# A change to a kernel

A Trainium2 kernel in Tile for eight cores. Each change is traced through the code before it is run; then its result is given, and at the end why.

## The inputs

From the reference program:

~~~python
D_MODEL = 1024
BATCH = 1
SEQ = 1024
DEPTH = 1
EXPAND = 2
D_MIX = EXPAND * D_MODEL
HEAD_DIM = 64
D_SSD = D_MIX // 2
D_SB = D_MIX - D_SSD
N_SSD_HEADS = D_SSD // HEAD_DIM
N_SB_HEADS = D_SB // HEAD_DIM
SSD_GROUPS = 2
SSD_STATE = 128
CONV_WIDTH = 4
D_CONV = D_SSD + 2 * SSD_GROUPS * SSD_STATE
SSD_CHUNK = 128
SB_BLOCK = 128
D_FF = -(-8 * D_MODEL // (3 * 256)) * 256
N_MOD = 6
EPS = 1e-6
IN_SPLITS = [int(s) for s in np.cumsum([D_SSD, D_CONV, N_SSD_HEADS, D_SB, D_SB])]
D_IN_PROJ = IN_SPLITS[-1] + D_SB
kernel_name = "hymba_ssd_stickbreaking_adaln_block"
_drawn_inputs = setup_float32
def setup_float32(seed: int = 0) -> dict:
    key = jax.random.key(0)
    ks = jax.random.split(key, 24)
    f32 = jnp.float32
    nrm = lambda k, shape, s: jax.random.normal(k, shape, f32) * s
    dt0 = jnp.exp(jax.random.uniform(ks[8], (DEPTH, N_SSD_HEADS), f32,
                                     float(np.log(1e-3)), float(np.log(1e-1))))
    dt_bias = dt0 + jnp.log(-jnp.expm1(-dt0))
    return {
        "x": nrm(ks[0], (BATCH, SEQ, D_MODEL), 1.0),
        "c": nrm(ks[1], (BATCH, D_MODEL), 1.0),
        "w_ada": nrm(ks[2], (DEPTH, D_MODEL, N_MOD * D_MODEL), 0.5 * D_MODEL ** -0.5),
        "b_ada": nrm(ks[3], (DEPTH, N_MOD * D_MODEL), 0.01),
        "norm1_w": 1.0 + nrm(ks[4], (DEPTH, D_MODEL), 0.02),
        "w_in": nrm(ks[5], (DEPTH, D_MODEL, D_IN_PROJ), D_MODEL ** -0.5),
        "conv_w": nrm(ks[6], (DEPTH, CONV_WIDTH, D_CONV), CONV_WIDTH ** -0.5),
        "conv_b": nrm(ks[7], (DEPTH, D_CONV), 0.01),
        "dt_bias": dt_bias,
        "a_log": jnp.log(jax.random.uniform(ks[9], (DEPTH, N_SSD_HEADS), f32, 1.0, 16.0)),
        "d_skip": 1.0 + nrm(ks[10], (DEPTH, N_SSD_HEADS), 0.02),
        "ssd_norm_w": 1.0 + nrm(ks[11], (DEPTH, D_SSD), 0.02),
        "q_norm_w": 1.0 + nrm(ks[12], (DEPTH, HEAD_DIM), 0.02),
        "k_norm_w": 1.0 + nrm(ks[13], (DEPTH, HEAD_DIM), 0.02),
        "w_out": nrm(ks[14], (DEPTH, D_MIX, D_MODEL), D_MIX ** -0.5),
        "norm2_w": 1.0 + nrm(ks[15], (DEPTH, D_MODEL), 0.02),
        "w_gate": nrm(ks[16], (DEPTH, D_MODEL, D_FF), D_MODEL ** -0.5),
        "w_up": nrm(ks[17], (DEPTH, D_MODEL, D_FF), D_MODEL ** -0.5),
        "w_down": nrm(ks[18], (DEPTH, D_FF, D_MODEL), D_FF ** -0.5),
    }
def setup_float32(seed=0):
    import zlib
    import numpy as np
    out = dict(_drawn_inputs(seed))
    spreads = {}
    factors = {'b_ada': 4.602,
     'norm1_w': 8.0,
     'conv_b': 47.218,
     'd_skip': 64.0,
     'ssd_norm_w': 24.376,
     'q_norm_w': 8.0,
     'k_norm_w': 8.0,
     'norm2_w': 8.0}
    for name, (base, spread) in spreads.items():
        noise = np.random.default_rng([zlib.crc32(name.encode()), seed]).standard_normal(out[name].shape)
        drawn = base * np.exp(spread * noise) if base else spread * noise
        out[name] = __import__('jax').numpy.asarray(drawn.astype(out[name].dtype))
    for name, factor in factors.items():
        out[name] = (out[name] * factor).astype(out[name].dtype)
    return out
def setup_inputs():
    return {k: jnp.asarray(v).astype(jnp.bfloat16) for k, v in setup_float32(0).items()}
~~~

## The kernel

This version passes the check below.

~~~python
from concourse import mybir
import concourse.bass as bass
import contextlib
F = mybir.dt.float32
B = mybir.dt.bfloat16
A = mybir.ActivationFunctionType
O = mybir.AluOpType
AX = mybir.AxisListType
RG = [list(range(8))]
MESH = ("core_a", "core_b", "hbm")
EPS = 1e-6
def input_shard_spec():
    return {
        "c": (None, MESH),
        "w_ada": (None, MESH, None),
        "dt_bias": (None, MESH),
        "a_log": (None, MESH),
        "d_skip": (None, MESH),
    }
def rev(ap):
    (ps, pn), (s, n) = ap.ap
    return bass.AP(ap.tensor, ap.offset + s * (n - 1), [[ps, pn], [-s, n]])
def kernel(tc, ins, outs):
    nc = tc.nc
    out = outs[0]
    sy, ac, ve, gp, pe = nc.sync, nc.scalar, nc.vector, nc.gpsimd, nc.tensor
    x = ins["x"][0]
    w_in = ins["w_in"][0]
    w_ada = ins["w_ada"][0]
    hs = lambda half: slice(half * 512, (half + 1) * 512)
    NOSYNC = mybir.DependencyInfo(mybir.DependencyClass.NoSync, mybir.DependencyReason.DATA)
    SYNC = mybir.DependencyInfo(mybir.DependencyClass.Sync, mybir.DependencyReason.DATA)
    SETOF = {A.Sigmoid: "sig", A.Softplus: "sp", A.Exp: "exp", A.Silu: "silu"}
    phase = {"set": None, "cur": [], "prev": []}
    def act(dst, src, func, **kw):
        i = ac.activation(dst, src, func, **kw)
        s = SETOF[func]
        if s != phase["set"]:
            phase["set"], phase["prev"], phase["cur"] = s, phase["cur"], []
        for nm in phase["prev"]:
            tc.add_manual_dep(i.ins, nm, NOSYNC, reason="table order")
        phase["cur"].append(i.ins.name)
        return i
    stream = []
    def chunk(dst, src, depth=3):
        i = sy.dma_start(out=dst, in_=src)
        if len(stream) >= depth:
            tc.add_manual_dep(i.ins, stream[-depth], SYNC, reason="paced weight stream")
        stream.append(i.ins.name)
    es = contextlib.ExitStack()
    cst = es.enter_context(tc.sbuf_pool(name="cst", bufs=1))
    frcm = tc.sbuf_pool(name="front", bufs=1, side="right")
    frp = frcm.__enter__()
    early = tc.sbuf_pool(name="early", bufs=1, side="right")
    ea = early.__enter__()
    ident = cst.tile([128, 128], B, name="ident")
    gp.memset(ident[:], 0.0)
    gp.affine_select(out=ident[:], in_=ident[:], pattern=[[1, 128]], compare_op=O.not_equal, fill=1.0,
                     base=0, channel_multiplier=-1)
    mhalf = cst.tile([128, 16], F, name="mhalf")
    gp.memset(mhalf[:], -0.5)
    warm = cst.tile([128, 512], B, name="warm")
    ve.memset(warm[:], 0.0)
    alog = cst.tile([128, 2], B, name="alog")
    cw = cst.tile([128, 1], B, name="c_col")
    sy.dma_start(out=cw[:], in_=ins["c"][0].rearrange("(p o) -> p o", o=1))
    xp = [ea.tile([128, 2, 1024], B, name=f"xp{i}", tag="xp", bufs=4) for i in range(4)]
    xt = [xp[i // 2][:, i % 2, :] for i in range(8)]
    def xload(i):
        return sy.dma_start(out=xp[i][:], in_=x[i * 256:(i + 1) * 256, :].rearrange("(n p) d -> p n d", p=128))
    sy.dma_start(out=alog[:], in_=ins["a_log"][0].partition_broadcast(128))
    xload(0)
    wa1 = ea.tile([128, 2048], B, name="wa1")
    sy.dma_start(out=wa1[:], in_=w_ada[:, 0:2048])
    for i in range(1, 3):
        xload(i)
    pid = nc.sync.partition_id()
    g = pid // 4
    wt = {}
    cols = {"k": 3600 + pid * 128, "q": 2576 + pid * 128, "v": 4624 + pid * 128,
            "x": 1024 + pid * 128, "B": 2048 + g * 128, "C": 2304 + g * 128, "z": pid * 128}
    def wcols(c0, n=128):
        return w_in[:, bass.ds(c0, n)].rearrange("(k p) d -> p k d", p=128)
    def wload(n):
        wt[n] = ea.tile([128, 8, 128], B, name="w_" + n)
        return sy.dma_start(out=wt[n][:], in_=wcols(cols[n]))
    rows = ea.tile([128, 128], B, name="rows")
    ve.memset(rows[:], 0.0)
    rows2 = ea.tile([128, 128], B, name="rows2")
    ve.memset(rows2[:], 0.0)
    r128 = lambda v: v.rearrange("(r p) -> r p", p=128)
    sy.dma_start(out=rows[0:48, :], in_=r128(ins["b_ada"][0]))
    sy.dma_start(out=rows[48:56, :], in_=r128(ins["norm1_w"][0]))
    dtb = cst.tile([128, 2], B, name="dtb")
    dsk = cst.tile([128, 1], B, name="dsk")
    ones = cst.tile([128, 128], B, name="ones")
    ve.memset(ones[:], 1.0)
    U = cst.tile([128, 128], B, name="U")
    gp.affine_select(out=U[:], in_=ones[:], pattern=[[1, 128]], compare_op=O.is_ge, fill=0.0,
                     base=0, channel_multiplier=-1)
    hb = cst.tile([128, 2], B, name="hb")
    ve.memset(hb[:], 0.0)
    ve.memset(hb[0:64, 0:1], 1.0)
    ve.memset(hb[64:128, 1:2], 1.0)
    ps = es.enter_context(tc.psum_pool(name="ps", bufs=1))
    cnt = [0]
    def pt(tag, shape=(128, 512), dt=F, bufs=1):
        cnt[0] += 1
        return ps.tile(list(shape), dt, tag=tag, name=f"{tag}_{cnt[0]}", bufs=bufs)
    mmt = lambda: pt("mm", bufs=2)
    lgt = lambda dt=F: pt("lg", (128, 1024), dt, bufs=2)
    tpt = lambda: pt("tp", (128, 1024), B)
    avt = lambda: pt("av")
    wp = mmt()
    for i in range(15):
        pe.matmul(wp[:], lhsT=warm[:, 0:128], rhs=warm[:], start=True, stop=True)
    cs = cst.tile([128, 1], F, name="cs")
    act(cs[:], cw[:], A.Exp, scale=-1.0)
    ve.tensor_scalar(out=cs[:], in0=cs[:], scalar1=1.0, scalar2=None, op0=O.add)
    ve.reciprocal(cs[:], cs[:])
    aa = cst.tile([128, 2], F, name="aa")
    act(aa[:], alog[:], A.Exp)
    csf = cst.tile([128, 1], F, name="csf")
    ve.tensor_tensor(out=csf[:], in0=cs[:], in1=cw[:], op=O.mult)
    csil = cst.tile([128, 2], B, name="csil")
    ve.tensor_copy(csil[:, 0:1], csf[:])
    ve.tensor_tensor(out=csil[:, 1:2], in0=csf[:], in1=csil[:, 0:1], op=O.subtract)
    def mods(wa, n, nm):
        mp = avt()
        for j in range(n):
            pe.matmul(mp[:, 2 * j:2 * j + 2], lhsT=wa[j // 8][:, (j % 8) * 128:(j % 8 + 1) * 128], rhs=csil[:], start=True, stop=True)
        mine = cst.tile([128, n], F, name="mine" + nm)
        last = ve.tensor_reduce(out=mine[:], in_=mp[:, 0:2 * n].rearrange("p (j t) -> p j t", t=2), axis=AX.X, op=O.add)
        every = cst.tile([128, 8, n], F, name="every" + nm)
        with tc.collective(replica_groups=RG, shared_outs=[every[:]], sems=1) as cc:
            (recv,) = cc.sems
            inc = cc.remote_dma_broadcast_einops(every[:], mine[:], remote_sem=recv, repeat="R p f -> S p R f")
            cc.wait_inc(recv, inc, acquire=[every[:]])
        return last, every
    def modsum(every, n, nm):
        md = cst.tile([128, n], F, name="md" + nm)
        ve.tensor_reduce(out=md[:], in_=every[:].rearrange("p r j -> p j r"), axis=AX.X, op=O.add)
        return md
    ss = cst.tile([128, 8], F, name="ss")
    rs = cst.tile([128, 8], F, name="rs")
    rsh = cst.tile([128, 8], B, name="rsh")
    dg = ea.tile([128, 8, 128], B, name="dg")
    junk = ea.tile([128, 2, 1024], B, name="junk")
    def invsqrt(dst, src, n, scale, eps=EPS):
        ve.tensor_scalar(out=dst, in0=src, scalar1=scale, scalar2=eps, op0=O.mult, op1=O.add)
        gp.tensor_tensor(out=dst, in0=dst, in1=mhalf[:, 0:n], op=O.pow)
    def xnorm(i0, after=None):
        ac.activation(junk[:, 1, :], xt[i0], A.Square, accum_out=ss[:, i0:i0 + 1])
        i = ve.scalar_tensor_tensor(out=junk[:, 0, :], in0=xt[i0 + 1], scalar=1.0, in1=xt[i0 + 1], op0=O.mult,
                                op1=O.mult, accum_out=ss[:, i0 + 1:i0 + 2])
        if after:
            tc.add_manual_dep(i.ins, after.ins.name, NOSYNC, reason="modulation first")
        sl = slice(i0, i0 + 2)
        invsqrt(rs[:, sl], ss[:, sl], 2, 1.0 / 1024)
        for i in (i0, i0 + 1):
            ve.tensor_scalar(out=dg[:, i, :], in0=ident[:], scalar1=rs[:, i:i + 1], scalar2=None, op0=O.mult)
    hT = ea.tile([128, 8, 1024], B, name="hT")
    def xtrans(half):
        l0, l1 = lgt(), lgt()
        m0, m1 = mmt(), mmt()
        t0, v0 = pt("tp"), avt()
        dst = [l0[:, 0:512], l0[:, 512:1024], l1[:, 0:512], l1[:, 512:1024], m0[:], m1[:], t0[:], v0[:]]
        for j in range(4):
            i = half * 4 + j
            for k in range(8):
                pe.matmul(dst[k][:, j * 128:(j + 1) * 128], lhsT=xt[i][:, k * 128:(k + 1) * 128], rhs=dg[:, i, :],
                          start=True, stop=True)
        return dst
    def evac(half, dst):
        for k in (4, 5, 0, 1, 2, 3, 6, 7):
            if k % 2:
                ve.tensor_scalar(out=hT[:, k, hs(half)], in0=dst[k], scalar1=a1[:, k:k + 1], scalar2=sh1[:, k:k + 1],
                                 op0=O.mult, op1=O.add)
            else:
                ac.activation(hT[:, k, hs(half)], dst[k], A.Identity, scale=a1[:, k:k + 1], bias=sh1[:, k:k + 1])
    xnorm(0)
    last, every1 = mods([wa1[:, 0:1024], wa1[:, 1024:2048]], 16, "1")
    i = xload(3)
    tc.add_manual_dep(i.ins, last.ins.name, SYNC, reason="exchange first")
    rp = tpt()
    pe.transpose(rp[:, 0:128], rows[:], ident[:])
    col1 = cst.tile([128, 56], F, name="col1")
    ve.tensor_copy(col1[:], rp[:, 0:56])
    wt["dt"] = ea.tile([128, 8, 2], B, name="w_dt")
    i = sy.dma_start(out=wt["dt"][:], in_=wcols(2560 + pid * 2, 2))
    tc.add_manual_dep(i.ins, last.ins.name, SYNC, reason="exchange first")
    for n in ("k", "q"):
        i = wload(n)
        tc.add_manual_dep(i.ins, last.ins.name, SYNC, reason="exchange first")
    sy.dma_start(out=dtb[:], in_=ins["dt_bias"][0].partition_broadcast(128))
    xnorm(2)
    d0 = xtrans(0)
    xnorm(4)
    md1 = modsum(every1, 16, "1")
    sh1 = cst.tile([128, 8], F, name="sh1")
    a1 = cst.tile([128, 8], F, name="a1")
    ve.tensor_tensor(out=sh1[:], in0=md1[:, 0:8], in1=col1[:, 0:8], op=O.add)
    ve.tensor_tensor(out=a1[:], in0=md1[:, 8:16], in1=col1[:, 8:16], op=O.add)
    a1i = ve.scalar_tensor_tensor(out=a1[:], in0=a1[:], scalar=1.0, in1=col1[:, 48:56], op0=O.add, op1=O.mult)
    xnorm(6, a1i)
    evac(0, d0)
    d1 = xtrans(1)
    evac(1, d1)
    sy.dma_start(out=rows2[56:64, :], in_=r128(ins["norm2_w"][0]))
    sy.dma_start(out=rows2[64:72, :], in_=r128(ins["ssd_norm_w"][0]))
    for h in range(2):
        sy.dma_start(out=rows2[72:73, h * 64:(h + 1) * 64], in_=ins["q_norm_w"][0:1, :])
        sy.dma_start(out=rows2[73:74, h * 64:(h + 1) * 64], in_=ins["k_norm_w"][0:1, :])
    for n in ("v", "x"):
        wload(n)
    ccol = [pid * 128, 1024 + g * 128, 1280 + g * 128]
    for j in range(3):
        sy.dma_start(out=rows2[75 + 4 * j:79 + 4 * j, :], in_=ins["conv_w"][0][:, bass.ds(ccol[j], 128)])
        sy.dma_start(out=rows2[87 + j:88 + j, :], in_=ins["conv_b"][0:1, bass.ds(ccol[j], 128)])
    for h in range(2):
        sy.dma_start(out=dsk[h * 64:(h + 1) * 64, :], in_=ins["d_skip"][0][h:h + 1].partition_broadcast(64))
    for n in ("B", "C", "z"):
        wload(n)
    wa2 = []
    for i in range(2):
        t = ea.tile([128, 2, 1024], B, name=f"wa2_{i}", tag="xp", bufs=4)
        sy.dma_start(out=t[:].rearrange("p a b -> p (a b)"), in_=w_ada[:, 2048 + i * 2048:4096 + i * 2048])
        wa2 += [t[:, 0, :], t[:, 1, :]]
    xown = cst.tile([128, 1024], B, name="xown")
    sy.dma_start(out=xown[:], in_=x[bass.ds(pid * 128, 128), :])
    wo = [cst.tile([128, 4, 1024], B, name=f"wo{i}", tag="wo", bufs=4) for i in range(4)]
    for i in range(4):
        chunk(wo[i][:], ins["w_out"][0].rearrange("(k p) d -> p k d", p=128)[:, 4 * i:4 * i + 4, :], 2)
    mixcm = tc.sbuf_pool(name="mixp", bufs=1)
    mix = mixcm.__enter__()
    smask = mix.tile([128, 1024], B, name="smask")
    gp.memset(smask[:], 0.0)
    gp.affine_select(out=smask[:, 896:1024], in_=smask[:, 896:1024], pattern=[[-1, 128]],
                     compare_op=O.is_gt, fill=1.0, base=0, channel_multiplier=1)
    Ts = [frp.tile([128, 1025], F, name=f"T{i}") for i in range(3)]
    for t in Ts:
        gp.memset(t[:, 1024:1025], 1.0)
    def proj(n, half):
        p = mmt()
        for k in range(8):
            pe.matmul(p[:], lhsT=wt[n][:, k, :], rhs=hT[:, k, hs(half)], start=(k == 0), stop=(k == 7))
        return p
    ET = mybir.EngineType
    fixed = tc.manual_schedule(engines={ET.PE, ET.Activation, ET.DVE})
    fixed.__enter__()
    ce2 = lambda t: t[:].rearrange("p (c e) -> p c e", e=2)
    bc3 = lambda t: t[:].unsqueeze(1).to_broadcast([128, 8, 2])
    dtp = avt()
    for t in range(8):
        for k in range(8):
            pe.matmul(dtp[:, 2 * t:2 * t + 2], lhsT=hT[:, k, t * 128:(t + 1) * 128], rhs=wt["dt"][:, k, :],
                      start=(k == 0), stop=(k == 7))
    dtr = cst.tile([128, 16], F, name="dtr")
    dtv = cst.tile([128, 16], F, name="dtv")
    adt = cst.tile([128, 16], F, name="adt")
    ah = cst.tile([128, 2, 16], B, name="ah")
    ve.tensor_tensor(out=ce2(dtr), in0=dtp[:, 0:16].rearrange("p (c e) -> p c e", e=2), in1=bc3(dtb), op=O.add)
    act(dtv[:], dtr[:], A.Softplus)
    rp = tpt()
    pe.transpose(rp[:, 0:128], rows2[:], ident[:])
    col = cst.tile([128, 128], F, name="col")
    ve.tensor_copy(col[:], rp[:, 0:128])
    qkw = cst.tile([128, 1], F, name="qkw")
    ve.tensor_tensor(out=qkw[:], in0=col[:, 72:73], in1=col[:, 73:74], op=O.mult)
    ve.scalar_tensor_tensor(out=ce2(adt), in0=ce2(dtv), scalar=-1.0, in1=bc3(aa), op0=O.mult, op1=O.mult)
    ve.tensor_copy(ah[:, 0, :], adt[:])
    ve.tensor_tensor(out=ah[:, 1, :], in0=adt[:], in1=ah[:, 0, :], op=O.subtract)
    khat = mix.tile([128, 1024], B, name="khat")
    qraw = mix.tile([128, 1024], B, name="qraw")
    kraw = mix.tile([128, 1024], B, name="kraw", tag="kraw")
    nrq = cst.tile([128, 16], F, name="nrq")
    sqs, rr = {}, {}
    def raw(nm, dst, half):
        p = proj(nm, half)
        ve.tensor_copy(dst[:, hs(half)], p[:])
        sq = mix.tile([128, 512], B, name="sq", tag="sq", bufs=2)
        ve.tensor_tensor(out=sq[:], in0=dst[:, hs(half)], in1=dst[:, hs(half)], op=O.mult)
        sqs[nm, half] = sq
    def sums(nm, half):
        p = avt()
        sq = sqs[nm, half]
        for t in range(4):
            pe.matmul(p[:, 2 * t:2 * t + 2], lhsT=sq[:, t * 128:(t + 1) * 128], rhs=hb[:], start=True, stop=True)
        r = cst.tile([128, 8], F, name=f"r{nm}{half}")
        invsqrt(r[:], p[:, 0:8], 8, 1.0 / 64)
        rr[nm, half] = r
    def kscale(half):
        r = rr["k", half]
        rhl = cst.tile([128, 2, 8], B, name=f"rkhl{half}")
        ve.tensor_copy(rhl[:, 0, :], r[:])
        ve.tensor_tensor(out=rhl[:, 1, :], in0=r[:], in1=rhl[:, 0, :], op=O.subtract)
        p = pt("tp")
        for t in range(4):
            for u in range(2):
                for h in range(2):
                    pe.matmul(p[64 * h:64 * h + 64, t * 128:(t + 1) * 128],
                              lhsT=rhl[:, u, 2 * t + h:2 * t + h + 1].to_broadcast([128, 64]), rhs=ident[:],
                              start=(u == 0), stop=(u == 1))
        ve.scalar_tensor_tensor(out=khat[:, hs(half)], in0=kraw[:, hs(half)], scalar=qkw[:], in1=p[:],
                                op0=O.mult, op1=O.mult)
    def qscale(half):
        ve.tensor_scalar(out=nrq[:, 8 * half:8 * half + 8], in0=rr["q", half][:], scalar1=-0.125, scalar2=None,
                         op0=O.mult)
    nacs = cst.tile([128, 16], F, name="nacs")
    dst_ = cst.tile([128, 16], F, name="dst_")
    dec = cst.tile([128, 16], F, name="dec")
    def cums():
        acp = avt()
        for j, lt in enumerate((U, ones)):
            for t in range(2):
                pe.matmul(acp[:, 16 * j:16 * j + 16], lhsT=lt[:], rhs=ah[:, t, :], start=(t == 0), stop=(t == 1))
        ve.tensor_scalar(out=nacs[:], in0=acp[:, 0:16], scalar1=-1.0, scalar2=None, op0=O.mult)
        ve.tensor_tensor(out=dst_[:], in0=acp[:, 16:32], in1=nacs[:], op=O.add)
        act(dec[:], acp[:, 16:32], A.Exp)
        act(dst_[:], dst_[:], A.Exp)
    E1 = mix.tile([128, 16, 128], B, name="E1")
    Ld = mix.tile([128, 16, 128], B, name="Ld")
    dps = {}
    def decay1(q4):
        p = lgt()
        c4 = slice(q4 * 4, q4 * 4 + 4)
        seg = mix.tile([128, 4, 128], F, name="seg", tag="seg", bufs=2)
        for j in range(4):
            ce = q4 * 4 + j
            for t in range(2):
                pe.matmul(p[:, j * 128:(j + 1) * 128], lhsT=ah[:, t, ce:ce + 1].to_broadcast([128, 128]), rhs=U[:],
                          start=(j == 0 and t == 0), stop=(t == 1), skip_group_check=True)
        act(E1[:, c4, :], p[:, 0:512].rearrange("p (j l) -> p j l", j=4), A.Exp)
        for j in range(4):
            ce = q4 * 4 + j
            ve.tensor_scalar(out=seg[:, j, :], in0=p[:, j * 128:(j + 1) * 128], scalar1=nacs[:, ce:ce + 1], scalar2=0.0,
                             op0=O.add, op1=O.min)
        act(Ld[:, c4, :], seg[:], A.Exp)
        gp.affine_select(out=Ld[:, c4, :], in_=Ld[:, c4, :], pattern=[[0, 4], [1, 128]], compare_op=O.is_ge, fill=0.0,
                         base=0, channel_multiplier=-1)
    diag = mix.tile([128, 12, 128], B, name="diag")
    for j in range(12):
        ac.activation(diag[:, j, :], ident[:], A.Identity, scale=col[:, 75 + j:76 + j])
    vt = mix.tile([128, 8, 128], B, name="vt")
    def vproj(hh):
        p = mmt()
        for t in range(4):
            tt = hh * 4 + t
            for k in range(8):
                pe.matmul(p[:, t * 128:(t + 1) * 128], lhsT=hT[:, k, tt * 128:(tt + 1) * 128], rhs=wt["v"][:, k, :],
                          start=(k == 0), stop=(k == 7))
        ac.copy(vt[:, hh * 4:hh * 4 + 4, :], p[:].rearrange("p (t d) -> p t d", t=4))
    us = {}
    def uproj(n, half):
        if half == 0:
            us[n] = mix.tile([128, 1028], B, name="u" + n, tag="u", bufs=3)
            gp.memset(us[n][:, 0:4], 0.0)
        p = proj(n, half)
        ac.copy(us[n][:, 4 + half * 512:4 + (half + 1) * 512], p[:])
    raw("k", kraw, 0)
    cums()
    raw("k", kraw, 1)
    sums("k", 0)
    raw("q", qraw, 0)
    sums("k", 1)
    decay1(0)
    kscale(0)
    raw("q", qraw, 1)
    sums("q", 0)
    decay1(1)
    kscale(1)
    vproj(0)
    qscale(0)
    sums("q", 1)
    decay1(2)
    decay1(3)
    uproj("x", 0)
    qscale(1)
    def a2a(src, nm):
        dst = cst.tile([128, 8, 128], B, name=nm)
        with tc.collective(replica_groups=RG, shared_outs=[dst[:]], sems=1) as cc:
            (recv,) = cc.sems
            inc = cc.remote_dma_broadcast_einops(dst[:], src[:], remote_sem=recv, rearrange="R p (S f) -> S p R f")
            cc.wait_inc(recv, inc, acquire=[dst[:]])
        return dst
    gm = cst.tile([128, 32], F, name="gm")
    a2 = cst.tile([128, 8], F, name="a2")
    g1, sh2, g2 = gm[:, 0:8], gm[:, 8:16], gm[:, 24:32]
    wgv = ins["w_gate"][0].rearrange("(k p) f -> p k f", p=128)
    wuv = ins["w_up"][0].rearrange("(k p) f -> p k f", p=128)
    wdv = ins["w_down"][0].rearrange("(k p) d -> p k d", p=128)
    groups = [(0, 4), (4, 4), (8, 4), (12, 4), (16, 4), (20, 2)]
    gu = {}
    wd = []
    wdk = lambda k: wd[0][:, k, :] if k < 8 else wd[1][:, k - 8, :]
    def load_gu(pool, i):
        f0, nf = groups[i]
        gu[i] = []
        for nm, v in (("g", wgv), ("u", wuv)):
            t = pool.tile([128, 8, nf * 128], B, name=f"w{nm}{i}")
            for c0 in range(0, nf * 128, 256):
                chunk(t[:, :, c0:c0 + 256], v[:, :, f0 * 128 + c0:f0 * 128 + c0 + 256])
            gu[i].append(t)
    def open_weights():
        wA = es.enter_context(tc.sbuf_pool(name="wA", bufs=1, side="right"))
        for i in range(4):
            load_gu(wA, i)
        wd.append(wA.tile([128, 8, 1024], B, name="wd0"))
        for i in range(0, 8, 2):
            chunk(wd[0][:, i:i + 2, :], wdv[:, i:i + 2, :])
    oT = mix.tile([128, 1024], B, name="oT")
    ws, wTs, ti = {}, {}, [0]
    def front(qb):
        n = (qb + 1) * 128
        zp = [lgt() for _ in range(2)]
        for c0 in range(0, n, 512):
            c1 = min(n, c0 + 512)
            for h in range(2):
                hp = slice(64 * h, 64 * h + 64)
                pe.matmul(zp[h][:, c0:c1], lhsT=qraw[hp, qb * 128:(qb + 1) * 128], rhs=khat[hp, c0:c1],
                          start=True, stop=True)
        for h in range(2):
            sp = frp.tile([128, 1024], F, name="sp", tag="sp", bufs=4)
            T = Ts[ti[0] % 3]
            ti[0] += 1
            w = ws[qb, h] = mix.tile([128, n], B, name=f"w{qb}_{h}")
            o = 1024 - n
            act(sp[:, 0:n], zp[h][:, 0:n], A.Sigmoid, scale=nrq[:, 2 * qb + h:2 * qb + h + 1])
            ve.tensor_tensor_scan(out=rev(T[:, o:1024]), data0=rev(sp[:, 0:n]), data1=rev(smask[:, o:1024]),
                                  initial=1.0, op0=O.mult, op1=O.max)
            gp.tensor_tensor(out=w[:], in0=T[:, o + 1:1025], in1=T[:, o:1024], op=O.subtract)
    def turn(qb, late=True):
        n = (qb + 1) * 128
        if late:
            for h in range(2):
                w = ws[qb, h]
                wT = wTs[qb, h] = mix.tile([128, 1024], B, name="wT", tag="wT", bufs=4)
                tp = lgt(B)
                for kb in range(qb + 1):
                    pe.transpose(tp[:, kb * 128:(kb + 1) * 128], w[:, kb * 128:(kb + 1) * 128], ident[:])
                if h:
                    ve.tensor_copy(wT[:, 0:n], tp[:, 0:n])
                else:
                    ac.copy(wT[:, 0:n], tp[:, 0:n])
            return
        wT = mix.tile([128, 1024], B, name="wT", tag="wT", bufs=4)
        tp = tpt()
        for h in range(2):
            wTs[qb, h] = wT[:, 512 * h:512 * h + n]
            for kb in range(qb + 1):
                pe.transpose(tp[:, 512 * h + kb * 128:512 * h + (kb + 1) * 128], ws[qb, h][:, kb * 128:(kb + 1) * 128],
                             ident[:])
        two = lambda t: t[:].rearrange("p (h n) -> p h n", h=2)[:, :, 0:n]
        ac.copy(two(wT), two(tp))
    def values(qb):
        ap_ = avt()
        for h in range(2):
            for kb in range(qb + 1):
                pe.matmul(ap_[64 * h:64 * h + 64, 0:128], lhsT=vt[:, kb, 64 * h:64 * h + 64],
                          rhs=wTs[qb, h][:, kb * 128:(kb + 1) * 128], start=(kb == 0), stop=(kb == qb))
        ve.tensor_copy(oT[:, qb * 128:(qb + 1) * 128], ap_[:, 0:128])
    conv = {}
    zs = mix.tile([128, 1024], B, name="zs")
    def zproj(half):
        p = proj("z", half)
        ac.copy(zs[:, hs(half)], p[:])
    def convolve(j, half):
        n = "xBC"[j]
        if half == 0:
            conv[n] = mix.tile([128, 1024], B, name="cv" + n)
        p = mmt()
        for t in range(4):
            o = 1 + t + half * 512
            pe.matmul(p[:], lhsT=diag[:, 4 * j + t, :], rhs=us[n][:, o:o + 512], start=(t == 0), stop=(t == 3))
        act(conv[n][:, hs(half)], p[:], A.Silu, bias=col[:, 87 + j:88 + j])
    slot = lambda nm: mix.tile([128, 1028], B, name=nm, tag="u", bufs=3)[:, 0:1024].rearrange("p (c d) -> p c d", c=8)
    flat = lambda t: t.rearrange("p c d -> p (c d)")
    v8 = lambda t: t.rearrange("p (m d) -> p m d", d=64)
    sd = {}
    def natural(hh):
        if hh == 0:
            sd["xdt"], sd["x2"], sd["Bn"] = slot("xdt"), slot("x2"), slot("Bn")
        m8 = slice(hh * 8, hh * 8 + 8)
        tp = pt("mm", (128, 1024), B, bufs=2)
        for c in range(4):
            cc_ = hh * 4 + c
            pe.transpose(tp[:, c * 128:(c + 1) * 128], conv["x"][:, cc_ * 128:(cc_ + 1) * 128], ident[:])
        for c in range(4):
            cc_ = hh * 4 + c
            pe.transpose(tp[:, 512 + c * 128:512 + (c + 1) * 128], conv["B"][:, cc_ * 128:(cc_ + 1) * 128], ident[:])
        bc = lambda t: t[:, m8].unsqueeze(2).to_broadcast([128, 8, 64])
        ve.tensor_tensor(out=v8(flat(sd["xdt"])[:, hs(hh)]), in0=v8(tp[:, 0:512]), in1=bc(dtv), op=O.mult)
        ac.copy(flat(sd["Bn"])[:, hs(hh)], tp[:, 512:1024])
        gp.tensor_tensor(out=v8(flat(sd["x2"])[:, hs(hh)]), in0=v8(flat(sd["xdt"])[:, hs(hh)]), in1=bc(dst_), op=O.mult)
    S = mix.tile([128, 8, 128], F, name="S")
    Sb = mix.tile([128, 8, 128], B, name="Sb")
    gp.memset(S[:, 0, :], 0.0)
    def states(hh):
        p = mmt()
        for j in range(4):
            c = hh * 4 + j
            pe.matmul(p[:, j * 128:(j + 1) * 128], lhsT=sd["Bn"][:, c, :], rhs=sd["x2"][:, c, :], start=True, stop=True)
        for j in range(4):
            c = hh * 4 + j
            if c == 7:
                break
            for e in range(2):
                es_ = slice(64 * e, 64 * e + 64)
                ve.scalar_tensor_tensor(out=S[:, c + 1, es_], in0=S[:, c, es_], scalar=dec[:, 2 * c + e:2 * c + e + 1],
                                        in1=p[:, j * 128 + 64 * e:j * 128 + 64 * e + 64], op0=O.mult, op1=O.add)
        ac.copy(Sb[:, hh * 4:hh * 4 + 4, :], S[:, hh * 4:hh * 4 + 4, :])
    Ld4 = Ld[:].rearrange("p (c e) l -> p c e l", e=2)
    E14 = E1[:].rearrange("p (c e) l -> p c e l", e=2)
    def scores(hh):
        c4 = slice(hh * 4, hh * 4 + 4)
        p = mmt()
        for j in range(4):
            sl = slice((hh * 4 + j) * 128, (hh * 4 + j + 1) * 128)
            pe.matmul(p[:, j * 128:(j + 1) * 128], lhsT=conv["B"][:, sl], rhs=conv["C"][:, sl], start=True, stop=True)
        for e in range(2):
            ve.tensor_tensor(out=Ld4[:, c4, e, :], in0=p[:].rearrange("p (c l) -> p c l", c=4), in1=Ld4[:, c4, e, :],
                             op=O.mult)
    def cdecay():
        CT3 = conv["C"][:].rearrange("p (c l) -> p c l", c=8)
        gp.tensor_tensor(out=E14[:, :, 0, :], in0=CT3, in1=E14[:, :, 0, :], op=O.mult)
        ve.tensor_tensor(out=E14[:, :, 1, :], in0=CT3, in1=E14[:, :, 1, :], op=O.mult)
    def yout(hh):
        if hh == 0:
            sd["yT"] = mix.tile([128, 1024], B, name="yT", tag="kraw")
        yT = sd["yT"]
        p = mmt()
        for j in range(4):
            c = hh * 4 + j
            for e in range(2):
                es_ = slice(64 * e, 64 * e + 64)
                o = p[es_, j * 128:(j + 1) * 128]
                pe.matmul(o, lhsT=sd["xdt"][:, c, es_], rhs=Ld4[:, c, e, :], start=True, stop=False)
                pe.matmul(o, lhsT=Sb[:, c, es_], rhs=E14[:, c, e, :], start=False, stop=True)
        yt0 = mix.tile([128, 512], B, name="yt0", tag="sq", bufs=2)
        ve.scalar_tensor_tensor(out=yt0[:], in0=conv["x"][:, hs(hh)], scalar=dsk[:], in1=p[:], op0=O.mult, op1=O.add)
        ve.tensor_tensor(out=yT[:, hs(hh)], in0=yt0[:], in1=zs[:, hs(hh)], op=O.mult)
    front(3)
    front(2)
    uproj("x", 1)
    front(7)
    vproj(1)
    uproj("B", 0)
    front(6)
    turn(3, False)
    uproj("B", 1)
    uproj("C", 0)
    front(5)
    values(3)
    turn(2, False)
    uproj("C", 1)
    zproj(0)
    front(4)
    values(2)
    zproj(1)
    front(1)
    front(0)
    _, every2 = mods(wa2, 32, "2")
    early.__exit__(None, None, None)
    frcm.__exit__(None, None, None)
    open_weights()
    convolve(0, 0)
    convolve(0, 1)
    turn(7)
    convolve(1, 0)
    convolve(1, 1)
    natural(0)
    values(7)
    natural(1)
    convolve(2, 0)
    convolve(2, 1)
    act(zs[:], zs[:], A.Silu)
    turn(6)
    states(0)
    states(1)
    cdecay()
    scores(0)
    values(6)
    scores(1)
    turn(5)
    yout(0)
    yout(1)
    Y = a2a(sd["yT"], "Yall")
    values(5)
    turn(4)
    turn(1)
    values(4)
    turn(0)
    values(1)
    values(0)
    md2 = modsum(every2, 32, "2")
    ve.tensor_tensor(out=gm[:], in0=md2[:], in1=col1[:, 16:48], op=O.add)
    ve.scalar_tensor_tensor(out=a2[:], in0=gm[:, 16:24], scalar=1.0, in1=col[:, 56:64], op0=O.add, op1=O.mult)
    fixed.__exit__(None, None, None)
    Os = a2a(oT, "Oall")
    def rbcast(r, n, nm):
        rhl = cst.tile([128, 2, n], B, name="hl" + nm)
        ve.tensor_copy(rhl[:, 0, :], r[:])
        ve.tensor_tensor(out=rhl[:, 1, :], in0=r[:], in1=rhl[:, 0, :], op=O.subtract)
        p = avt()
        for j in range(n):
            for u in range(2):
                pe.matmul(p[:, j * 128:(j + 1) * 128], lhsT=rhl[:, u, j:j + 1].to_broadcast([128, 128]), rhs=ident[:],
                          start=(u == 0), stop=(u == 1))
        return p
    ysq = mix.tile([128, 1028], B, name="ysq", tag="u", bufs=3)[:, 0:1024].rearrange("p (c d) -> p c d", c=8)
    gp.tensor_tensor(out=ysq, in0=Y[:], in1=Y[:], op=O.mult)
    gnp = avt()
    for gg in range(2):
        for r in range(4):
            pe.matmul(gnp[:, gg:gg + 1], lhsT=ysq[:, 4 * gg + r, :], rhs=ones[:, 0:1], start=(r == 0), stop=(r == 3))
    gr = cst.tile([128, 2], F, name="gr")
    invsqrt(gr[:], gnp[:, 0:2], 2, 1.0 / 512)
    grb = rbcast(gr, 2, "g")
    Yn = cst.tile([128, 8, 128], B, name="Yn")
    for r in range(8):
        ve.scalar_tensor_tensor(out=Yn[:, r, :], in0=Y[:, r, :], scalar=col[:, 64 + r:65 + r], in1=grb[:, (r // 4) * 128:(r // 4 + 1) * 128],
                                op0=O.mult, op1=O.mult)
    mps = [mmt(), mmt()]
    def out_proj(src, k0, each=None):
        for dd in range(8):
            for k in range(8):
                pe.matmul(mps[dd // 4][:, (dd % 4) * 128:(dd % 4 + 1) * 128],
                          lhsT=wo[(k0 + k) // 4][:, k % 4, dd * 128:(dd + 1) * 128], rhs=src[:, k, :],
                          start=(k0 == 0 and k == 0 and dd % 4 == 0), stop=(k0 == 8 and k == 7), skip_group_check=True)
            if each:
                each(dd)
    out_proj(Yn, 0)
    mixcm.__exit__(None, None, None)
    fin = es.enter_context(tc.sbuf_pool(name="fin", bufs=1))
    xoT = fin.tile([128, 8, 128], B, name="xoT")
    tpx = tpt()
    for k in range(8):
        pe.transpose(tpx[:, k * 128:(k + 1) * 128], xown[:, k * 128:(k + 1) * 128], ident[:])
    ac.copy(xoT[:].rearrange("p k t -> p (k t)"), tpx[:])
    for i in (4, 5):
        load_gu(fin, i)
    wd.append(fin.tile([128, 14, 1024], B, name="wd1"))
    for i in range(0, 14, 2):
        chunk(wd[1][:, i:i + 2, :], wdv[:, 8 + i:10 + i, :])
    x1 = fin.tile([128, 8, 128], F, name="x1")
    x1q = fin.tile([128, 8, 128], B, name="x1q")
    def residual(dd):
        ve.scalar_tensor_tensor(out=x1[:, dd, :], in0=mps[dd // 4][:, (dd % 4) * 128:(dd % 4 + 1) * 128],
                                scalar=g1[:, dd:dd + 1], in1=xoT[:, dd, :], op0=O.mult, op1=O.add)
        ac.activation(x1q[:, dd, :], x1[:, dd, :], A.Square)
    out_proj(Os, 8, residual)
    sp2 = avt()
    for k in range(8):
        pe.matmul(sp2[:, 0:1], lhsT=x1q[:, k, :], rhs=ones[:, 0:1], start=(k == 0), stop=(k == 7))
    r2 = fin.tile([128, 1], F, name="r2")
    invsqrt(r2[:], sp2[:, 0:1], 1, 1.0 / 1024)
    r2b = rbcast(r2, 1, "r2")
    h2 = fin.tile([128, 8, 128], B, name="h2")
    for k in range(8):
        h2f = fin.tile([128, 128], F, name="h2f", tag="h2f", bufs=3)
        ve.scalar_tensor_tensor(out=h2f[:], in0=x1[:, k, :], scalar=a2[:, k:k + 1], in1=r2b[:, 0:128],
                                op0=O.mult, op1=O.mult)
        ac.activation(h2[:, k, :], h2f[:], A.Identity, bias=sh2[:, k:k + 1])
    actT = fin.tile([128, 22, 128], B, name="actT")
    for i, (f0, nf) in enumerate(groups):
        pp = lgt()
        for wgt, o in ((gu[i][0], 0), (gu[i][1], 512)):
            for f in range(nf):
                for k in range(8):
                    pe.matmul(pp[:, o + f * 128:o + (f + 1) * 128], lhsT=wgt[:, k, f * 128:(f + 1) * 128], rhs=h2[:, k, :],
                              start=(k == 0), stop=(k == 7))
        sg = fin.tile([128, 512], F, name="sgl", tag="sgl", bufs=2)
        act(sg[:, 0:nf * 128], pp[:, 0:nf * 128], A.Silu)
        ve.tensor_tensor(out=actT[:, f0:f0 + nf, :].rearrange("p f t -> p (f t)"), in0=pp[:, 512:512 + nf * 128],
                         in1=sg[:, 0:nf * 128], op=O.mult)
    ov = out[0].rearrange("(n p) d -> p n d", p=128)
    for dq in range(4):
        mp = mmt()
        tpo = tpt()
        for d in range(2):
            dd = dq * 2 + d
            for k in range(22):
                pe.matmul(mp[:, d * 128:(d + 1) * 128], lhsT=wdk(k)[:, dd * 128:(dd + 1) * 128], rhs=actT[:, k, :],
                          start=(k == 0), stop=(k == 21))
            x2o = fin.tile([128, 128], B, name="x2o", tag="x2o", bufs=2)
            ve.scalar_tensor_tensor(out=x2o[:], in0=mp[:, d * 128:(d + 1) * 128], scalar=g2[:, dd:dd + 1],
                                    in1=x1[:, dd, :], op0=O.mult, op1=O.add)
            pe.transpose(tpo[:, d * 128:(d + 1) * 128], x2o[:], ident[:])
        res = fin.tile([128, 256], B, name=f"res{dq}")
        ve.tensor_copy(res[:], tpo[:, 0:256])
        ogt = cst.tile([128, 4, 1024], B, name=f"og{dq}", tag="wo", bufs=4)
        og = ogt[:, 0:2, :].rearrange("p a (b f) -> p (a b) f", f=256)
        with tc.collective(replica_groups=RG, shared_outs=[og], sems=1) as cc:
            (recv,) = cc.sems
            inc = cc.remote_dma_broadcast_einops(og, res[:], remote_sem=recv, repeat="R p f -> S p R f")
            cc.wait_inc(recv, inc, acquire=[og])
        sy.dma_start(out=ov[:, :, dq * 256:(dq + 1) * 256], in_=og)
    es.close()
~~~

## The check

Each version is built for the chip and then run in the instruction-level simulator with its race detector on. The run must end, and the outputs must be finite and agree with the reference within bounds. A version can fail by a data race, a semaphore race, a deadlock, NaN or inf, wrong values, a read of memory that it has not written, or a refusal by the build. The simulator fills memory that was never written with NaN and refuses most reads of bytes that still belong to an earlier tile. Tile gives a tile its slot at its first write; tiles of one tag take their slots in the order in which the code first writes them, while other ready work may be reordered; a deadlock over slots is found when the kernel is built. The race detector takes semaphore waits and drains, with what follows from them, as order. Queue order serves between TensorE's matmuls and transposes, except in the row-tile case below; on another engine it does not order a compute instruction's write after an earlier compute instruction's read, whatever the distance. It also counts as data races, when nothing orders them, two engines on one PSUM bank and 32-partition quadrant, reads included; two matmuls from different row tiles of one tiling mode into one bank and quadrant; and two Pool instructions in which different Q7 cores both read or both write the same 16 partitions, the cores being counted from each operand's start partition. A wait on an engine's compute instruction covers its earlier compute instructions. Most reads of SBUF or PSUM bytes last written under another tensor's name are refused, padding included.

## Change 1, to the kernel above

~~~diff
--- before.py
+++ after.py
@@ -160,24 +160,23 @@
         for i in (i0, i0 + 1):
             ve.tensor_scalar(out=dg[:, i, :], in0=ident[:], scalar1=rs[:, i:i + 1], scalar2=None, op0=O.mult)
     hT = ea.tile([128, 8, 1024], B, name="hT")
-    def xtrans(half):
-        l0, l1 = lgt(), lgt()
-        m0, m1 = mmt(), mmt()
-        t0, v0 = pt("tp"), avt()
-        dst = [l0[:, 0:512], l0[:, 512:1024], l1[:, 0:512], l1[:, 512:1024], m0[:], m1[:], t0[:], v0[:]]
+    def xtrans(half, dst):
         for j in range(4):
             i = half * 4 + j
-            for k in range(8):
+            for k in dst:
                 pe.matmul(dst[k][:, j * 128:(j + 1) * 128], lhsT=xt[i][:, k * 128:(k + 1) * 128], rhs=dg[:, i, :],
                           start=True, stop=True)
-        return dst
     def evac(half, dst):
-        for k in (4, 5, 0, 1, 2, 3, 6, 7):
+        for k in dst:
             if k % 2:
                 ve.tensor_scalar(out=hT[:, k, hs(half)], in0=dst[k], scalar1=a1[:, k:k + 1], scalar2=sh1[:, k:k + 1],
                                  op0=O.mult, op1=O.add)
             else:
                 ac.activation(hT[:, k, hs(half)], dst[k], A.Identity, scale=a1[:, k:k + 1], bias=sh1[:, k:k + 1])
+    def six():
+        l0, l1 = lgt(), lgt()
+        t0, v0 = pt("tp"), avt()
+        return {0: l0[:, 0:512], 1: l0[:, 512:1024], 2: l1[:, 0:512], 3: l1[:, 512:1024], 4: t0[:], 5: v0[:]}
     xnorm(0)
     last, every1 = mods([wa1[:, 0:1024], wa1[:, 1024:2048]], 16, "1")
     i = xload(3)
@@ -194,7 +193,9 @@
         tc.add_manual_dep(i.ins, last.ins.name, SYNC, reason="exchange first")
     sy.dma_start(out=dtb[:], in_=ins["dt_bias"][0].partition_broadcast(128))
     xnorm(2)
-    d0 = xtrans(0)
+    d0 = six()
+    d0[6], d0[7] = mmt()[:], mmt()[:]
+    xtrans(0, d0)
     xnorm(4)
     md1 = modsum(every1, 16, "1")
     sh1 = cst.tile([128, 8], F, name="sh1")
@@ -204,8 +205,6 @@
     a1i = ve.scalar_tensor_tensor(out=a1[:], in0=a1[:], scalar=1.0, in1=col1[:, 48:56], op0=O.add, op1=O.mult)
     xnorm(6, a1i)
     evac(0, d0)
-    d1 = xtrans(1)
-    evac(1, d1)
     sy.dma_start(out=rows2[56:64, :], in_=r128(ins["norm2_w"][0]))
     sy.dma_start(out=rows2[64:72, :], in_=r128(ins["ssd_norm_w"][0]))
     for h in range(2):
@@ -250,26 +249,29 @@
     fixed.__enter__()
     ce2 = lambda t: t[:].rearrange("p (c e) -> p c e", e=2)
     bc3 = lambda t: t[:].unsqueeze(1).to_broadcast([128, 8, 2])
-    dtp = avt()
-    for t in range(8):
-        for k in range(8):
-            pe.matmul(dtp[:, 2 * t:2 * t + 2], lhsT=hT[:, k, t * 128:(t + 1) * 128], rhs=wt["dt"][:, k, :],
-                      start=(k == 0), stop=(k == 7))
     dtr = cst.tile([128, 16], F, name="dtr")
     dtv = cst.tile([128, 16], F, name="dtv")
     adt = cst.tile([128, 16], F, name="adt")
     ah = cst.tile([128, 2, 16], B, name="ah")
-    ve.tensor_tensor(out=ce2(dtr), in0=dtp[:, 0:16].rearrange("p (c e) -> p c e", e=2), in1=bc3(dtb), op=O.add)
-    act(dtv[:], dtr[:], A.Softplus)
-    rp = tpt()
-    pe.transpose(rp[:, 0:128], rows2[:], ident[:])
+    def timestep():
+        dtp = avt()
+        for t in range(8):
+            for k in range(8):
+                pe.matmul(dtp[:, 2 * t:2 * t + 2], lhsT=hT[:, k, t * 128:(t + 1) * 128], rhs=wt["dt"][:, k, :],
+                          start=(k == 0), stop=(k == 7))
+        ve.tensor_tensor(out=ce2(dtr), in0=dtp[:, 0:16].rearrange("p (c e) -> p c e", e=2), in1=bc3(dtb), op=O.add)
+        act(dtv[:], dtr[:], A.Softplus)
+    def adecay():
+        ve.scalar_tensor_tensor(out=ce2(adt), in0=ce2(dtv), scalar=-1.0, in1=bc3(aa), op0=O.mult, op1=O.mult)
+        ve.tensor_copy(ah[:, 0, :], adt[:])
+        ve.tensor_tensor(out=ah[:, 1, :], in0=adt[:], in1=ah[:, 0, :], op=O.subtract)
     col = cst.tile([128, 128], F, name="col")
-    ve.tensor_copy(col[:], rp[:, 0:128])
     qkw = cst.tile([128, 1], F, name="qkw")
-    ve.tensor_tensor(out=qkw[:], in0=col[:, 72:73], in1=col[:, 73:74], op=O.mult)
-    ve.scalar_tensor_tensor(out=ce2(adt), in0=ce2(dtv), scalar=-1.0, in1=bc3(aa), op0=O.mult, op1=O.mult)
-    ve.tensor_copy(ah[:, 0, :], adt[:])
-    ve.tensor_tensor(out=ah[:, 1, :], in0=adt[:], in1=ah[:, 0, :], op=O.subtract)
+    def columns():
+        rp = tpt()
+        pe.transpose(rp[:, 0:128], rows2[:], ident[:])
+        ve.tensor_copy(col[:], rp[:, 0:128])
+        ve.tensor_tensor(out=qkw[:], in0=col[:, 72:73], in1=col[:, 73:74], op=O.mult)
     khat = mix.tile([128, 1024], B, name="khat")
     qraw = mix.tile([128, 1024], B, name="qraw")
     kraw = mix.tile([128, 1024], B, name="kraw", tag="kraw")
@@ -289,11 +291,14 @@
         r = cst.tile([128, 8], F, name=f"r{nm}{half}")
         invsqrt(r[:], p[:, 0:8], 8, 1.0 / 64)
         rr[nm, half] = r
-    def kscale(half):
+    khl = {}
+    def ksplit(half):
         r = rr["k", half]
-        rhl = cst.tile([128, 2, 8], B, name=f"rkhl{half}")
+        rhl = khl[half] = cst.tile([128, 2, 8], B, name=f"rkhl{half}")
         ve.tensor_copy(rhl[:, 0, :], r[:])
         ve.tensor_tensor(out=rhl[:, 1, :], in0=r[:], in1=rhl[:, 0, :], op=O.subtract)
+    def kscale(half):
+        rhl = khl[half]
         p = pt("tp")
         for t in range(4):
             for u in range(2):
@@ -321,26 +326,27 @@
     E1 = mix.tile([128, 16, 128], B, name="E1")
     Ld = mix.tile([128, 16, 128], B, name="Ld")
     dps = {}
-    def decay1(q4):
+    def decays(pair):
         p = lgt()
-        c4 = slice(q4 * 4, q4 * 4 + 4)
-        seg = mix.tile([128, 4, 128], F, name="seg", tag="seg", bufs=2)
-        for j in range(4):
-            ce = q4 * 4 + j
-            for t in range(2):
-                pe.matmul(p[:, j * 128:(j + 1) * 128], lhsT=ah[:, t, ce:ce + 1].to_broadcast([128, 128]), rhs=U[:],
-                          start=(j == 0 and t == 0), stop=(t == 1), skip_group_check=True)
-        act(E1[:, c4, :], p[:, 0:512].rearrange("p (j l) -> p j l", j=4), A.Exp)
-        for j in range(4):
-            ce = q4 * 4 + j
-            ve.tensor_scalar(out=seg[:, j, :], in0=p[:, j * 128:(j + 1) * 128], scalar1=nacs[:, ce:ce + 1], scalar2=0.0,
-                             op0=O.add, op1=O.min)
-        act(Ld[:, c4, :], seg[:], A.Exp)
-        gp.affine_select(out=Ld[:, c4, :], in_=Ld[:, c4, :], pattern=[[0, 4], [1, 128]], compare_op=O.is_ge, fill=0.0,
+        for q in range(2):
+            q4 = 2 * pair + q
+            for j in range(4):
+                ce = q4 * 4 + j
+                for t in range(2):
+                    pe.matmul(p[:, q * 512 + j * 128:q * 512 + (j + 1) * 128],
+                              lhsT=ah[:, t, ce:ce + 1].to_broadcast([128, 128]), rhs=U[:],
+                              start=(j == 0 and t == 0), stop=(t == 1), skip_group_check=True)
+        c8 = slice(pair * 8, pair * 8 + 8)
+        act(E1[:, c8, :], p[:].rearrange("p (j l) -> p j l", j=8), A.Exp)
+        for j in range(8):
+            ce = pair * 8 + j
+            act(Ld[:, ce, :], p[:, j * 128:(j + 1) * 128], A.Exp, bias=nacs[:, ce:ce + 1])
+        gp.affine_select(out=Ld[:, c8, :], in_=Ld[:, c8, :], pattern=[[0, 8], [1, 128]], compare_op=O.is_ge, fill=0.0,
                          base=0, channel_multiplier=-1)
     diag = mix.tile([128, 12, 128], B, name="diag")
-    for j in range(12):
-        ac.activation(diag[:, j, :], ident[:], A.Identity, scale=col[:, 75 + j:76 + j])
+    def diagonals():
+        for j in range(12):
+            ve.tensor_scalar(out=diag[:, j, :], in0=ident[:], scalar1=col[:, 75 + j:76 + j], scalar2=None, op0=O.mult)
     vt = mix.tile([128, 8, 128], B, name="vt")
     def vproj(hh):
         p = mmt()
@@ -357,24 +363,33 @@
             gp.memset(us[n][:, 0:4], 0.0)
         p = proj(n, half)
         ac.copy(us[n][:, 4 + half * 512:4 + (half + 1) * 512], p[:])
+    d1 = six()
+    xtrans(1, d1)
     raw("k", kraw, 0)
+    evac(1, d1)
+    d1 = {6: pt("tp")[:], 7: avt()[:]}
+    xtrans(1, d1)
+    evac(1, d1)
+    raw("q", qraw, 0)
+    columns()
+    timestep()
+    raw("k", kraw, 1)
+    adecay()
+    sums("k", 0)
+    sums("q", 0)
     cums()
-    raw("k", kraw, 1)
-    sums("k", 0)
-    raw("q", qraw, 0)
+    decays(0)
+    raw("q", qraw, 1)
+    ksplit(0)
     sums("k", 1)
-    decay1(0)
+    decays(1)
     kscale(0)
-    raw("q", qraw, 1)
-    sums("q", 0)
-    decay1(1)
-    kscale(1)
-    vproj(0)
     qscale(0)
     sums("q", 1)
-    decay1(2)
-    decay1(3)
-    uproj("x", 0)
+    diagonals()
+    vproj(0)
+    ksplit(1)
+    kscale(1)
     qscale(1)
     def a2a(src, nm):
         dst = cst.tile([128, 8, 128], B, name=nm)
@@ -541,6 +556,7 @@
         ve.tensor_tensor(out=yT[:, hs(hh)], in0=yt0[:], in1=zs[:, hs(hh)], op=O.mult)
     front(3)
     front(2)
+    uproj("x", 0)
     uproj("x", 1)
     front(7)
     vproj(1)
~~~

### Trace

1. Hunks in order.
 - `xtrans(half, dst)` and `evac(half, dst)` take a dictionary. `six()` takes two `lg`, one `tp` and one `av` tile for k = 0..5.
 - `d0` adds two `mm` tiles for k = 6, 7. The half-1 transposes leave this place.
 - The time step, decay product and `rows2` transpose become `timestep`, `adecay` and `columns`.
 - `kscale` is split into `ksplit` and `kscale`, joined by `khl`.
 - `decay1` becomes `decays(pair)`: one two-bank `lg` tile, `seg` gone, `Ld` written by Exp with `bias=nacs`.
 - `diag` moves from ScalarE to VectorE.
 - The call order changes, and half 1 of `hT` is now made inside the fixed schedule.
 - `uproj("x", 0)` moves after `front(2)`.

2. PSUM for half 0. `six()` holds 2+2+1+1 banks and the two `mmt()` tiles hold 2, so 8 in all. For k = 0 the output is `l0[:, 0:512]`, for k = 5 `v0`, for k = 7 the second `mm`. Each is one 2 KiB bank and j = 0..3 writes columns 0, 128, 256, 384. The earlier holders `wp`, `mp` and `rp` have their last accesses earlier in the code. `evac` walks the same keys. Nothing is lost here.

3. Half 1: can the slots lock? The PE order is `xtrans(1, d1)` for k = 0..5, the eight matmuls of `raw("k", kraw, 0)` in `mm`, then k = 6, 7 in new `tp` and `av` tiles. These need `evac(1, d1)` of k = 4 (ScalarE) and k = 5 (VectorE). VectorE first copies `kraw` and squares it, needing only the `mm` product already issued on PE. No ring forms. `proj("k", 0)` reads columns 0..511 of `hT`, all eight k written by `evac(0, d0)`. `timestep` reads t = 0..7 and stands after the second `evac(1, d1)`, so every column has a writer before it.

4. Does `wa2` overwrite x data that the later half-1 transposes need? The `wa2` tiles share tag `xp` with 4 slots. Half 1 uses `xt[4]` to `xt[7]`, which live in `xp[2]` and `xp[3]`. The first two slots can be given up after half 0 and the norms, and two new tiles need just two slots. Tile holds each write until its slot's old accessors finish, so the `wa2` loads do not depend on half 1.

5. Tag `sq` has `bufs=2`, and the squares now come as k0, q0, k1, q1. The third is written in `raw("k", kraw, 1)`, before `sums("k", 0)` reads k0 in code order. Is this a deadlock? VectorE stops at the square of k1 until the k0 slot is free. PE goes on from `proj("k", 1)` to the four matmuls of `sums("k", 0)`. Their `av` tile follows `dtp`, whose only reader is the `dtr` add, earlier on VectorE. Their operand k0 is complete. So PE finishes, the slot frees and VectorE resumes. The fourth square, q1, needs q0, already read by `sums("q", 0)`. The wait crosses engines but closes no ring.

6. The `av` chain: `d1[5]`, `d1[7]`, `dtp`, sums k0, sums q0, cums, sums k1, sums q1. Sums q0 on PE waits for the VectorE scaling of sums k0, after `adecay`, which needs Softplus on ScalarE. ScalarE has only evacuations before it. The `tp` chain is `d1[4]`, `d1[6]`, `rp`, kscale 0, kscale 1, each emptied before the next needs it.

7. New names. `khl[0]` is set by `ksplit(0)` before `kscale(0)`, and `khl[1]` likewise. `col` and `qkw` are written by `columns()` before `kscale` and `diagonals`. `rr["q", 0]` precedes `qscale(0)`. `diag` on VectorE has bf16 `ident` in SBUF and an fp32 per-partition scalar, which is legal. `uproj("x", 0)` still precedes half 1 and the convolution.

8. `decays` on PSUM: q = 0 writes columns 0..511, q = 1 columns 512..1023, each one bank. `start` is set once per bank, at j = 0, t = 0. By the Trainium skill's PSUM page that clears that bank's bits, so later columns overwrite and then add. For ce = 0, 7, 15 the source columns are 0, 896 and 896 of their pair tiles, matching `nacs[:, ce:ce+1]`. PE writes finish before ScalarE reads, and no VectorE reader remains. Indices are right.

9. Values in `decays`. Before, `seg` was formed with `op0=O.add, op1=O.min` and `scalar2=0.0`, so Exp saw nothing above 0. Now it is `act(Ld[:, ce, :], p[...], A.Exp, bias=nacs[:, ce:ce + 1])`. The element at partition s, column l is exp(acs[l] − acs[s]). For l < s this exponent is positive, since `adt` is negative and the sum falls with position. The mask comes only afterwards in `gp.affine_select`.

10. How large? `norm1_w` is about 8 and `w_in` has deviation 1/32 over 1024 rows, so the raw time step has deviation near 8. Softplus of that averages about 3. `a_log` gives rates of 1 to 16. At s = 127, l = 0 the exponent is about 127·3·1 ≈ 380 for the slowest head and thousands for a fast one. Exp leaves fp32 and bf16 above about 88. Even about thirty positions suffice at the slowest rate, so every chunk and head writes +inf into `Ld`.

11. Does the inf reach the output? `affine_select` with `fill=0.0` selects rather than multiplies, so the l < s entries should become 0 before `scores` uses them. The kept l ≥ s entries have nonpositive exponents up to rounding. The final values would probably stay right. But ScalarE has stored inf and Pool reads it as input: inf on the way, which the removed `min` prevented. Whether the simulator stops at such a value is not shown in the printed lines.

12. Other exponentials: `E1` takes exp of acs ≤ 0, `dec` of a negative total, `dst_` of total minus acs ≤ 0. All remain finite.

13. Weighing: slots, order, operands and indices close. The one fault is the unclamped Exp, certain on every schedule with these inputs. The forecast is an infinite intermediate in `Ld`; the alternative is a pass, should only outputs be examined, since the select discards those entries.

Verdict before the run: it produces NaN or inf (chance of passing: 30 in 100).

### Result

The version produced NaN or inf.

~~~text
concourse.bass_interp.WorkerFailure: Worker process crashed during simulation: 1 (exit code 1), 2 (exit code 1), 3 (exit code 1), 4 (exit code 1), 5 (exit code 1), 6 (exit code 1), 7 (exit code 1), 8 (exit code 1)
Worker 1 raised bass_rust.NonfiniteError: dt.float32@lg_24_545_set:[[1024, 128], [1, 128]]_acted has 6941 nonfinite elements, 42.364501953125%
(The other workers' errors are in this exception's `raised`, and on stderr.)
~~~

## Trying a fix

Step 9 found it. `lg_24` is the `p` of `decays(0)`; `[[1024, 128], [1, 128]]` is one `Ld` Exp's 128 by 128 input, and 6941 of 16384 elements are 42.36%, within the 8128 having l < s. The repair restores the `min` before Exp.

~~~diff
--- before.py
+++ after.py
@@ -339,7 +339,12 @@
         c8 = slice(pair * 8, pair * 8 + 8)
         act(E1[:, c8, :], p[:].rearrange("p (j l) -> p j l", j=8), A.Exp)
-        for j in range(8):
-            ce = pair * 8 + j
-            act(Ld[:, ce, :], p[:, j * 128:(j + 1) * 128], A.Exp, bias=nacs[:, ce:ce + 1])
+        for q in range(2):
+            c0 = pair * 8 + q * 4
+            seg = mix.tile([128, 4, 128], F, name="seg", tag="seg", bufs=2)
+            for j in range(4):
+                o = (q * 4 + j) * 128
+                ve.tensor_scalar(out=seg[:, j, :], in0=p[:, o:o + 128], scalar1=nacs[:, c0 + j:c0 + j + 1], scalar2=0.0,
+                                 op0=O.add, op1=O.min)
+            act(Ld[:, c0:c0 + 4, :], seg[:], A.Exp)
         gp.affine_select(out=Ld[:, c8, :], in_=Ld[:, c8, :], pattern=[[0, 8], [1, 128]], compare_op=O.is_ge, fill=0.0,
                          base=0, channel_multiplier=-1)
~~~

Every `Ld` exponent is now at most 0, so Exp is finite, and the mask still zeroes l < s. `seg` takes back the 4 KiB per partition it had in the passing version. The third `seg` waits for ScalarE's Exp of the first, which needs nothing later on VectorE, so no ring forms. What remains is a fault in the later reordered calls that the early stop hid; the traced slots and operands make that unlikely. Chance of passing: 86 in 100.

The patched version passed the check.

The run confirms that capping the exponent removes the nonfinite result and that the calls after it hold under the simulator. The patched version was not run on a chip. It cures the fault and adds no spare order. It gives up the change's Exp straight from PSUM with `bias=nacs`: `seg` and its VectorE adds return. The two-bank `lg` tile and new call order stay. The `min` could likely be written back into `p` instead, once `E1` has read it; no run tried that.

## Why change 1 failed

The deciding rule comes from the message: a nonfinite activation result ends the run where it arises, whether or not a later instruction would discard it. `gp.affine_select` with `fill=0.0` therefore came too late. Before the change, `op1=O.min` with `scalar2=0.0` capped the exponent before Exp.

On a chip the select would replace those entries before `scores` reads `Ld`, so only the checker objects; that was not run.

The trace in hindsight. The forecast was right, and step 9 decided it: the lost `min` lets positive exponents into Exp before the mask.

Step 10, "Softplus of that averages about 3", leaves out `dt_bias`, which is roughly −7 to −2; the mean is nearer 1.5. Its "≈ 380" becomes about 190, and "about thirty positions" about 60 at the slowest rate; the overflow stands.

Step 6, "ScalarE has only evacuations before it", is false: the Exp calls for `cs` and `aa` and the Squares of `xnorm` also come before Softplus.

Step 11's statement that the select discards inf rested on the name and `fill=0.0`; no run tested it, since the failing version stopped earlier and the patched version gives the select no inf. Its open doubt, whether the simulator stops at an intermediate, is settled: it stops at ScalarE's result.

To carry over. When a change drops a clamp before an exponential and leaves a later mask to discard the bad half, work out the exponent's range in that half, because the checker stops at the nonfinite activation before the mask runs.
